# A change to a kernel

A Trainium2 kernel in raw Bass. Each change is traced through the code before it is run; then its result is given, and at the end why.

## The inputs

From the reference program:

~~~python
D_MODEL = 1024
BATCH = 1
SEQ = 256
DEPTH = 1
CHUNK = 64
Q_BLOCK = 128
N_MEM = 256
MIX_WIDTH = D_MODEL
FOX_WIDTH = MIX_WIDTH // 2
HGRN_WIDTH = MIX_WIDTH - FOX_WIDTH
FOX_HEAD_DIM = 64
FOX_HEADS = FOX_WIDTH // FOX_HEAD_DIM
HGRN_KEY_DIM = 128
HGRN_HEADS = HGRN_WIDTH // HGRN_KEY_DIM
HGRN_VAL_DIM = HGRN_WIDTH // HGRN_HEADS
X_HEADS = 4
X_HEAD_DIM = D_MODEL // X_HEADS
D_FF = 4 * D_MODEL
EPS = 1e-6
SPLITS = (FOX_WIDTH, FOX_WIDTH, FOX_WIDTH, FOX_HEADS, HGRN_WIDTH, HGRN_WIDTH, HGRN_WIDTH, HGRN_WIDTH)
IN_COLS = sum(SPLITS)
MEM_TOKENS = 256
N_MEM_HEADS = 4
DH_MEM = 128
MEM_WIDTH = N_MEM_HEADS * DH_MEM
N_DIFF_HEADS = 8
DH_DIFF = 64
DIFF_Q_WIDTH = N_DIFF_HEADS * 2 * DH_DIFF
DIFF_V_WIDTH = N_DIFF_HEADS * 2 * DH_DIFF
POOL_WINDOWS = (2, 4, 8, 16)
POOL_GROUPS = len(POOL_WINDOWS)
POOL_GROUP_WIDTH = 128
POOL_WIDTH = POOL_GROUPS * POOL_GROUP_WIDTH
N_BRANCHES = 3
D_FF_2 = 2816
CONV_WIDTH = 3
NORM_EPS = 1e-6
_drawn_inputs = setup_inputs
def setup_inputs(seed=0):
    out = dict(first_inputs(seed))
    for name, value in second_inputs(seed + 1).items():
        if name != "x":
            out[name + "_2"] = value
    return out
def setup_inputs(seed=0):
    import zlib
    import numpy as np
    out = dict(_drawn_inputs(seed))
    spreads = {}
    factors = {'norm_mix_g': 2.892,
     'hgrn_lb_logits': 8.0,
     'hgrn_norm_g': 5.323,
     'norm_x_g': 8.0,
     'norm_mem_g': 8.0,
     'lambda_q1_2': 64.0,
     'lambda_k1_2': 3.225,
     'lambda_q2_2': 22.04,
     'norm_mem_2': 8.0,
     'conv_b_2': 3.411,
     'norm_ff_g': 8.0,
     'lambda_k2_2': 8.0,
     'subln_g_2': 8.0,
     'pool_scale_2': 8.0}
    for name, (base, spread) in spreads.items():
        noise = np.random.default_rng([zlib.crc32(name.encode()), seed]).standard_normal(out[name].shape)
        drawn = base * np.exp(spread * noise) if base else spread * noise
        out[name] = __import__('jax').numpy.asarray(drawn.astype(out[name].dtype))
    for name, factor in factors.items():
        out[name] = (out[name] * factor).astype(out[name].dtype)
    return out
~~~

## The kernel

This version passes the check below. Parts that the changes do not touch are left out, as marked.

~~~python
from contextlib import ExitStack
import concourse.bass as bass
from concourse import mybir
F32 = mybir.dt.float32
F32R = mybir.dt.float32r
U32 = mybir.dt.uint32
BF16 = mybir.dt.bfloat16
ALU = mybir.AluOpType
ACT = mybir.ActivationFunctionType
AX = mybir.AxisListType.X
P = 128
D = 1024
KT = D // P
T = 256
TT = T // P
# ... lines 16 to 21 left out
RING = 3
SLAB = 2048
NEG = -1e30
EPS = 1e-6
# ... lines 26 to 29 left out
PAD = 16
def plan(w):
    slabs, first = [], {}
    def cols(name, wt, c0, n, nk=8, c=256, evac="act", k0=0):
        first[name] = len(slabs)
        for j in range(n):
            ap = wt[k0 * P:(k0 + nk) * P, c0 + j * c:c0 + (j + 1) * c].rearrange("(k p) c -> p k c", p=P)
            slabs.append(("T", ap, nk, c, evac))
    def half(name, wt, c0, n, evac="act"):
        first[name] = len(slabs)
# ... lines 40 to 43 left out
    def rows(name, wt, n, evac="dve"):
        first[name] = len(slabs)
# ... lines 46 to 48 left out
    wi = w["w_in"]
# ... lines 50 to 61 left out
    rows("wo", w["w_out"], 4)
    cols("xq", w["w_xq"], 0, 4)
    rows("xo", w["w_xo"], 4)
# ... lines 65 to 76 stand in the diff
    rows("w3", w["w_out_2"], 4)
    first["cv"] = len(slabs)
# ... lines 79 to 83 left out
def two_blocks(nc, w, out):
# ... lines 85 to 88 left out
    slabs, first = plan(w)
    NS = len(slabs)
    act_evacs, dve_evacs, a, d = [], [], 0, 0
# ... lines 92 to 98 left out
    with ExitStack() as ctx:
        def sem(name):
            return ctx.enter_context(nc.semaphore(name))
# ... lines 102 to 111 left out
        xn = sb("xn", [P, TT, D])
        junk = sb("junk", [P, 512], BF16)
        kmT = sb("kmT", [P, 4, T])
        vm = sb("vm", [P, TT, 512])
        ident = sb("ident", [P, P])
        cols = sb("cols", [P, 256])
        negF = sb("negF", [P, T], F32R)
        pick = sb("pick", [P, FOX_H], F32R)
        dg = sb("dg", [P, TT, P])
        ss = sb("ss", [P, 10, 2, 2])
        rs = sb("rs", [P, 10, 2])
        half_neg = sb("half_neg", [P, 16])
        small = sb("small", [P, 64])
        mx = sb("mx", [P, 4, 4])
        nmx = sb("nmx", [P, 4, 4])
        den = sb("den", [P, 4, 4])
        rden = sb("rden", [P, 4, 4])
# ... lines 129 to 143 left out
                fs = sb("fs", [P, 2, 384], at=r1)
# ... lines 145 to 157 left out
            hid_hi = sb("hid_hi", [P, FF1 // P, T], F32R, at=r3)
            hid_lo = sb("hid_lo", [P, FF1 // P, T], F32R, at=r3)
            ru = sb("ru", [P, 512], at=r3)
            sq = sb("sq", [P, 512], at=r3)
            gbc = sb("gbc", [P, D], at=r3)
        with ExitStack() as r4:
            qdT = sb("qdT", [P, KT, T], at=r4)
            kdT = sb("kdT", [P, KT, T], at=r4)
            vd = sb("vd", [P, TT, D], at=r4)
            upad = sb("upad", [P, 4, PAD + T], at=r4)
            uw = sb("uw", [P, 2, PAD + T], at=r4)
            qmT = sb("qmT", [P, 4, T], at=r4)
            gates = sb("gates", [P, 24, T], at=r4)
            sb("gap_p", [P, 16], at=r4)
            phi = sb("phi", [P, 4, T], F32R, at=r4)
            plo = sb("plo", [P, 4, T], F32R, at=r4)
# ... lines 174 to 181 left out
            pw = sb("pw", [P, 4, P], at=r4)
# ... lines 183 to 193 left out
        tb = ctx.enter_context(nc.psum_tensor("tb", [P, 4, 512], F32))
        acc = ctx.enter_context(nc.psum_tensor("acc", [P, 2, TT, 512], F32))
# ... lines 196 to 203 stand in the diff
        x_in = [sem(f"x_in{q}") for q in range(4)]
        first_rows_in, piece_hi, piece_lo = sem("first_rows_in"), sem("piece_hi"), sem("piece_lo")
        piece_in = {(r, p): sem(f"piece_in{r}_{p}") for r in range(RING) for p in range(3)}
        spread_made, spread_kept, x_scaled = sem("spread_made"), sem("spread_kept"), sem("x_scaled")
        rows_in, lam_in, bias_in, mem_in, mem2_in = (sem(n) for n in "rows_in lam_in bias_in mem_in mem2_in".split())
        pw_in, gfin_in, gpost_in, gpost2_in, stored = (sem(n) for n in "pw_in gfin_in gpost_in gpost2_in stored".split())
        act_link, dve_link, pool_link = sem("act_link"), sem("dve_link"), sem("pool_link")
        warm_ready = sem("warm_ready")
# ... lines 212 to 218 stand in the diff
        fox = sems("fox", "scores read max exp p pt ptc pv pvhi pvlo")
        cr = sems("cr", "scores max exp p pt ptc pv pvhi pvlo")
        df = sems("df", "scores read max exp p pt ptc pv o")
        me = sems("me", "scores max exp p pt ptc pv pvhi pvlo")
        ffn = sems("ffn", "sq hi lo")
        pl = sems("pl", "ready mm hi lo")
        lamx, oss, ors, gx, gates_ready, h_ready, post_made = (
            sem(n) for n in "lamx oss ors gx gates_ready h_ready post_made".split())
# ... lines 227 to 241 stand in the diff
        pieces_before = {n: sum(PIECES[m] - 1 for m in PIECES if m < n) for n in PIECES}
# ... lines 243 to 257 stand in the diff
            else:
                engine.wait_ge(slab_done, n + 1)
# ... lines 260 to 285 left out
        def turn_steps(name, q):
            t, c = BY_HALF[q]
# ... lines 288 to 293 stand in the diff
        def lvl_view(t, m):
            half = 1 << (m - 1)
            return t.rearrange("p (g r u) -> p g r u", r=2, u=half)
        START = {"x": 16, "rec": 32, "h1": 16, "h2": 16, "x2": 16, "a": 16, "h4": 16}
        def home(room, name):
            return room[:, START[name]:START[name] + KT * T].rearrange("p (k t) -> p k t", k=KT)
        XHI = {n: home(xhi_room, n) for n in START}
        XLO = {n: home(xlo_room, n) for n in START}
        block = ctx.enter_context(nc.Block())
        @block.sync
        def _(sp):
            def load(n, src=None, wait=None):
# ... lines 306 to 308 left out
                dst, src = slab(raw, n, nk), ap if src is None else src
# ... lines 310 to 343 left out
            for n in names[1:]:
                sp.dma_start(fs[C[n]:C[n] + 8, 0, 0:P], w[n].rearrange("a (k p) -> (a k) p", p=P)).then_inc(rows_in, 16)
            for p in range(PIECES[RING]):
                load_piece(RING, p)
            sp.dma_start(fs[64:68, 0, 0:P], w["pool_scale_2"].rearrange("a (k p) -> (a k) p", p=P)).then_inc(rows_in, 16)
# ... lines 349 to 354 stand in the diff
            sp.dma_start(small[0:8, 59:60], w["fox_f_bias"].rearrange("a h -> h a"),
                         allow_slow_non_contiguous=True).then_inc(bias_in, 16)
            for i, n in enumerate(("lambda_q1_2", "lambda_k1_2", "lambda_q2_2", "lambda_k2_2")):
                sp.dma_start(fpt[:, 0, 64 * i:64 * i + 64], w[n].broadcast_to([P, 64])).then_inc(lam_in, 16)
# ... lines 359 to 377 left out
        def _(pool):
            count = [0]
            def link(ins):
                count[0] += 1
                ins.then_inc(pool_link, 1)
                pool.wait_ge(pool_link, count[0])
# ... lines 384 to 398 left out
            def diagonal(name, t):
# ... lines 400 to 406 stand in the diff
                for t in range(TT):
                    pool.wait_ge(nrm["ss"], SS[name] + 2 * t + 2)
                    link(pool.tensor_scalar(rs[:, k, t:t + 1], ss[:, k, t, 0:1], ss[:, k, t, 1:2], EPS, ALU.add, ALU.add))
                    pool.tensor_tensor(rs[:, k, t:t + 1], rs[:, k, t:t + 1], half_neg[:, 0:1], ALU.pow).then_inc(nrm["rs"], 1)
                    if name in DG:
                        diagonal(name, t)
            def scale_cross():
# ... lines 414 to 418 left out
                pool.tensor_scalar(rden[:, 0, 2:4], rs[:, k, :], -1.0, None, ALU.mult).then_inc(nrm["rs"], 2)
            def square_scale():
                k = NORM["h2"]
                pool.wait_ge(nrm["ss"], SS["h2"] + 4)
                link(pool.tensor_tensor(rs[:, k, :], ss[:, k, :, 0], ss[:, k, :, 1], ALU.add))
# ... lines 424 to 439 stand in the diff
                t = lvl[:, m - 1, :].rearrange("p (g r u) -> p g r u", r=2, u=half)[:, :, 1, :]
# ... lines 441 to 443 left out
            pool.sem_inc(consts_ready, 1)
# ... lines 445 to 472 left out
            pool.wait_ge(hg["ss"], 1)
            link(pool.tensor_scalar(small[:, 8:16], small[:, 0:8], 1.0 / P, EPS, ALU.mult, ALU.add))
            pool.tensor_tensor(small[:, 8:16], small[:, 8:16], half_neg[:, 0:8], ALU.pow).then_inc(hg["rs"], 1)
            scale_cross()
# ... lines 477 to 482 stand in the diff
            pool.memset(uw[:, :, 0:PAD], 0.0)
# ... lines 484 to 486 left out
            link(pool.iota(rcnt[:, :], [[1, PAD]], base=1, channel_multiplier=0, allow_small_or_imprecise_dtypes=True))
            select(ndist[:, 0:P], [[-1, P]], 0, 1, ALU.is_ge, NEG)
            select(ndist[:, 256:384], [[-1, P]], 0, 1, ALU.is_ge, NEG)
# ... lines 490 to 496 stand in the diff
                    dst = uw[:, b, :]
                    link(pool.tensor_tensor(dst[:, PAD:], src[:, PAD:], src[:, PAD - width:PAD + T - width], ALU.add))
                    src, width, b = dst, 2 * width, 1 - b
                n = win - 1
                dst = uw[:, b, :]
# ... lines 502 to 504 left out
            pool.sem_inc(pl["ready"], 1)
# ... lines 506 to 515 left out
        def _(pe):
            def mm3(o, a_hi, a_lo, b_hi, b_lo, start, stop):
                pe.matmul(o, a_hi, b_hi, start=start, stop=False)
                pe.matmul(o, a_hi, b_lo, start=False, stop=False)
                return pe.matmul(o, a_lo, b_hi, start=False, stop=stop)
# ... lines 521 to 523 left out
            def emptied(n):
                if slabs[n][4] == "act":
                    pe.wait_ge(act_emptied, act_evacs[n])
                else:
                    pe.wait_ge(dve_emptied, dve_evacs[n])
            def t_slab(n, hi, lo, bank, value=None, fresh=None):
                split_ready(n, value)
                nk = slabs[n][2]
                a_hi, a_lo = slab(whi, n, nk), low_slab(n, nk)
                for c in range(slabs[n][3] // P):
                    o = tb[:, bank + c // 2, (c % 2) * T:(c % 2) * T + T]
                    for k in range(nk):
                        if fresh and c == 0 and k % 2 == 0:
                            pe.wait_ge(fil["lo"], sum(FILL[fresh]) - 3 + k // 2)
                        last = mm3(o, a_hi[:, k, c * P:(c + 1) * P], a_lo[:, k, c * P:(c + 1) * P],
                                   hi[:, k, :], lo[:, k, :], k == 0, k == nk - 1)
                last.then_inc(slab_done, 1)
# ... lines 541 to 588 left out
            def turn(name, q):
# ... lines 590 to 592 left out
                t = BY_HALF[q][0]
                for _, g, bank, _ in turn_steps(name, q):
# ... lines 595 to 608 stand in the diff
            def first_slab(name, bank):
                n = TURNED[name] + 1
# ... lines 611 to 625 left out
            def filled(name):
                g0, n = FILL[name]
                pe.wait_ge(fil["hi"], g0 + n)
                pe.wait_ge(fil["lo"], g0 + n)
            def keep_clock(n, bank=tb[:, 3, 0:P]):
                for _ in range(n):
                    pe.transpose(bank, ident[:, :], ident[:, :])
# ... lines 633 to 673 left out
            for n in range(A, first["fv"]):
# ... lines 675 to 680 left out
                else:
                    t_slab(n, XHI["x"], XLO["x"], X_BANK[n])
# ... lines 683 to 689 stand in the diff
                                            ident[0:66, 0:66])
# ... lines 691 to 874 left out
            def t_loop(name, iters, fresh):
                n0 = first[name]
# ... lines 877 to 884 left out
            n0 = first["w1"] + 1
            with pe.Fori(0, 5) as i:
# ... lines 887 to 908 stand in the diff
                    emptied(first["kd"] + 3)
# ... lines 910 to 926 left out
            def diff_values(i):
# ... lines 928 to 933 left out
                pe.matmul(acc[:, 0, 1, P:T], dpt[:, T:384], vd[:, 1, v], start=False, stop=True).then_inc(df["pv"], 1)
            def mem_scores(i):
                if i:
# ... lines 937 to 942 stand in the diff
            def mem_transpose(i):
                pe.wait_ge(me["p"], i + 1)
                if i:
                    pe.wait_ge(me["ptc"], i)
# ... lines 947 to 951 left out
            def mem_values(i):
                pe.wait_ge(me["ptc"], i + 1)
                if i:
                    pe.wait_ge(me["pvlo"], i)
                for mt in range(TT):
# ... lines 957 to 965 stand in the diff
                if i < 8:
                    diff_scores(i)
                elif i == 8:
# ... lines 969 to 974 stand in the diff
                    pe.wait_ge(df["o"], 8)
                if 10 <= i <= 13:
# ... lines 977 to 989 stand in the diff
                if j:
                    emptied(first["ga"] + 10)
                    emptied(first["ga"] + 11)
                t_slab(first["pb"] + j, phi, plo, 2 - 2 * j)
            pe.wait_ge(gx, 1)
            fill_rows("a", xn)
            pe.wait_ge(me["pvlo"], 4)
            for j in range(2):
                emptied(first["pb"] + 1 - j)
                t_slab(first["mb"] + j, ohi, olo, 2 * j)
            filled("a")
            emptied(first["mb"])
# ... lines 1002 to 1020 left out
        def _(act):
            count = [0]
            def link(ins):
                count[0] += 1
                ins.then_inc(act_link, 1)
                act.wait_ge(act_link, count[0])
            def hi(n, value=None):
                if n >= NS:
                    return
                if value is None:
                    act.wait_ge(raw_landed[n % RING], landed[n])
                    if n >= RING:
                        act.wait_ge(slab_done, n - RING + 1)
                else:
                    act.wait_ge(raw_landed[n % RING], value[0])
                    act.wait_ge(slab_done, value[1])
                m = slabs[n][2] * slabs[n][3]
                act.activation(whi[:, n % RING, :m], raw[:, n % RING, :m], ACT.Copy).then_inc(hi_ready, 1)
            def loop_hi(i, n):
                hi(n, (i * (landed[n] - landed[n - RING]) + landed[n], i * RING + (n - RING + 1)))
            def empty(n, out, func=ACT.Copy, src=None, **kw):
                act.wait_ge(slab_done, n + 1)
                return act.activation(out, src, func, **kw)
            def tbank(n):
                return tb[:, n % 2, :]
            def sumsq(name, src, quarters=range(4), of=None, counted=None):
                k = NORM[name]
                for q in quarters:
# ... lines 1049 to 1055 stand in the diff
                    order = BY_HALF if name in TURNED else QUARTERS
                    t, c = order[q]
                    s = acc[:, c, t, :] if of is not None else quarter(src, q, order)
                    act.activation(junk[:, :], s, ACT.Square, scale=D ** -0.5, accum_out=ss[:, k, t, c:c + 1]).then_inc(nrm["ss"], 1)
            def fill(name, dst, gain, k0=0, shared=False):
                for count, g, cut in fill_steps(name):
                    act.wait_ge(fil["t"], count)
                    o = fill_bank(name, g).rearrange("p (k t) -> p k t", k=2)
                    for k in range(2):
                        kt = k0 + g * 2 + k
                        c = gain if shared else gain + kt
                        last = act.activation(dst[:, kt, cut], o[:, k, cut], ACT.Copy, scale=cols[:, c:c + 1])
                    last.then_inc(fil["hi"], 1)
            def turned(name, q, gain):
                for count, g, bank, cut in turn_steps(name, q):
                    act.wait_ge(fil["t"], count)
                    for k in range(2):
                        kt = 2 * g + k
                        last = act.activation(XHI[name][:, kt, cut], bank[:, k * P:k * P + P], ACT.Copy,
                                              scale=cols[:, gain + kt:gain + kt + 1])
                    last.then_inc(fil["hi"], 1)
# ... lines 1077 to 1285 left out
            n0 = first["w1"]
# ... lines 1287 to 1296 left out
            n0 = first["w2"]
            with act.Fori(0, 4) as i:
                for u in range(RING):
# ... lines 1300 to 1325 stand in the diff
                    act.wait_ge(df["max"], 2 * i + c + 1)
                    s = ds_[:, c, :]
# ... lines 1328 to 1339 left out
                last.then_inc(df["o"], 1)
            def mem_exp(i):
# ... lines 1342 to 1348 stand in the diff
                if i:
                    act.wait_ge(me["pv"], i)
                act.activation(mpt[:, :], acc[:, 1, 1, :], ACT.Copy).then_inc(me["ptc"], 1)
# ... lines 1352 to 1367 stand in the diff
                    mem_copy(i - 9)
                hi(n + RING)
# ... lines 1370 to 1373 left out
                if 10 <= i <= 13:
# ... lines 1375 to 1389 stand in the diff
            hi(first["pb"] + 1 + RING)
# ... lines 1391 to 1439 left out
        def _(dve):
            count = [0]
            def link(ins):
                count[0] += 1
                ins.then_inc(dve_link, 1)
                dve.wait_ge(dve_link, count[0])
            def lo(n, value=None):
                if n >= NS:
                    return
                dve.wait_ge(hi_ready, n + 1 if value is None else value)
                m = slabs[n][2] * slabs[n][3]
                dve.tensor_tensor(low(n), raw[:, n % RING, :m], whi[:, n % RING, :m].bitcast(F32),
                                  ALU.subtract).then_inc(lo_ready, 1)
            def loop_lo(i, n):
                lo(n, i * RING + (n + 1))
            def fill(name, dst_hi, dst, gain, k0=0, shared=False):
                for count, g, cut in fill_steps(name):
                    dve.wait_ge(fil["hi"], count)
                    o = fill_bank(name, g).rearrange("p (k t) -> p k t", k=2)
                    for k in range(2):
                        kt = k0 + g * 2 + k
                        c = gain if shared else gain + kt
                        last = dve.scalar_tensor_tensor(dst[:, kt, cut], o[:, k, cut], cols[:, c:c + 1],
                                                        dst_hi[:, kt, cut].bitcast(F32), ALU.mult, ALU.subtract)
                    last.then_inc(fil["lo"], 1)
            def tbank(n):
                return tb[:, n % 2, :]
            def turned(name, q, gain):
                for count, g, bank, cut in turn_steps(name, q):
                    dve.wait_ge(fil["hi"], count)
                    for k in range(2):
                        kt = 2 * g + k
                        last = dve.scalar_tensor_tensor(XLO[name][:, kt, cut], bank[:, k * P:k * P + P],
# ... lines 1473 to 1484 stand in the diff
                add(2)
                turned(name, 1, gain)
                add(3)
                dve.wait_ge(nrm["src"], SRC[name] + 4)
# ... lines 1489 to 1524 left out
            dve.wait_ge(cols_t, 2)
# ... lines 1526 to 1531 stand in the diff
                                   ALU.mult))
            dve.tensor_reduce(den[:, 3, 0:2], fpt[:, 1, 0:128].rearrange("p (a c) -> p a c", a=2), AX, ALU.add)\
# ... lines 1534 to 1737 left out
                dve.tensor_tensor(dst, sq[:, :], src_hi.bitcast(F32), ALU.subtract).then_inc(ffn["lo"], 1)
                dve.wait_ge(ffn["lo"], k)
            n0 = first["w1"]
# ... lines 1741 to 1751 left out
            n0 = first["w2"]
            with dve.Fori(0, 4) as i:
                for u in range(RING):
# ... lines 1755 to 1777 stand in the diff
                    if c == 0:
# ... lines 1779 to 1800 left out
            def mem_max(i):
# ... lines 1802 to 1808 stand in the diff
                for t in range(TT):
                    last = dve.tensor_scalar(ms[:, t * T:t * T + T], ms[:, t * T:t * T + T], rden[:, 2, t:t + 1], None, ALU.mult)
                last.then_inc(me["p"], 1)
            def mem_lo(i):
                dve.wait_ge(me["pvhi"], i + 1)
# ... lines 1814 to 1828 stand in the diff
                    mem_lo(i - 10)
# ... lines 1830 to 1837 left out
                if i == 10:
                    dve.wait_ge(ors, 1)
                    for t in range(TT):
# ... lines 1841 to 1851 stand in the diff
            def times_gate(n, bank, g, width):
                dve.wait_ge(slab_done, n + 1)
# ... lines 1854 to 1971 left out
~~~

## The check

Each version is built for the chip and then run in the instruction-level simulator with its race detector on. The run must end, and the outputs must be finite and agree with the reference within bounds. A version can fail by a data race, a semaphore race, a deadlock, NaN or inf, wrong values, a read of memory that it has not written, or a refusal by the build. The simulator fills memory that was never written with NaN and refuses most reads of bytes that still belong to an earlier tile. The race detector takes semaphore waits and drains, with what follows from them, as order. Queue order serves between TensorE's matmuls and transposes, except in the row-tile case below; on another engine it does not order a compute instruction's write after an earlier compute instruction's read, whatever the distance. It also counts as data races, when nothing orders them, two engines on one PSUM bank and 32-partition quadrant, reads included; two matmuls from different row tiles of one tiling mode into one bank and quadrant; and two Pool instructions in which different Q7 cores both read or both write the same 16 partitions, the cores being counted from each operand's start partition. A wait on an engine's compute instruction covers its earlier compute instructions. Most reads of SBUF or PSUM bytes last written under another tensor's name are refused, padding included.

## Change 1, to the kernel above

~~~diff
--- before.py
+++ after.py
@@ -65,12 +65,12 @@
     cols("w1", w["w1"], 0, 16)
     rows("w2", w["w2"], 16)
     wi = w["w_in_2"]
-    cols("qd", wi, 0, 4)
-    cols("kd", wi, 1024, 4)
+    cols("qd", wi, 0, 4, evac="dve")
+    cols("kd", wi, 1024, 4, evac="dve")
+    cols("up", wi, 3072, 2, evac="dve")
     rows("vd", wi[:, 2048:3072], 4, evac="act")
-    cols("up", wi, 3072, 2)
     cols("qm", wi, 3584, 2)
-    cols("ga", wi, 4096, 12)
+    cols("ga", wi, 4096, 12, evac="dve")
     cols("pb", w["w_pool_branch_2"], 0, 2, nk=4, c=512, evac="dve")
     cols("mb", w["w_mem_branch_2"], 0, 2, nk=4, c=512, evac="dve")
     cols("ab", w["w_attn_branch_2"], 0, 4, evac="dve")
@@ -196,8 +196,8 @@
         names = ["norm_mix_g", "norm_x_g", "norm_mem_g", "norm_ff_g", "norm_mix_pre_2", "norm_mem_2", "norm_ffn_pre_2"]
         C = {n: 8 * i + (8 if i else 0) for i, n in enumerate(names)}
         C["pool_scale_2"], C["lb"], C["hgrn_norm_g"], C["subln_g_2"], C["conv_b_2"] = 64, 8, 68, 69, 70
-        C["conv_w_2"] = 114
-        NC0, NCW = 114, 132
+        C["final_norm_g"], C["conv_w_2"] = 114, 122
+        NC0, NCW = 122, 132
         raw_landed = [sem(f"raw_landed{i}") for i in range(RING)]
         hi_ready, lo_ready, slab_done = sem("hi_ready"), sem("lo_ready"), sem("slab_done")
         act_emptied, dve_emptied = sem("act_emptied"), sem("dve_emptied")
@@ -212,7 +212,8 @@
         consts_ready, cols_t, cols_ready, lam_ready, lb_ready = (
             sem(n) for n in "consts_ready cols_t cols_ready lam_ready lb_ready".split())
         nrm = sems("nrm", "src ss rs dg")
-        part_done = sem("part_done")
+        part_done, gained_fin, factor_made, factor_kept = (
+            sem(n) for n in "part_done gained_fin factor_made factor_kept".split())
         fil = sems("fil", "t hi lo")
         hg = sems("hg", "ln sf sq qs d e z prod merged out sq2 ss rs rec rd gsig gg kk")
         fx = sems("fx", "z l F")
@@ -227,15 +228,15 @@
         mix = sems("mix", "f hi lo")
         cvs = sems("cvs", "base tap1 y gelu f hi lo")
         FILL, g0 = {}, 0
-        BY_TILE = ("x2", "h4")
+        BY_TILE = ("h4",)
         for name, n in (("x", 4), ("mem", 4), ("mem2", 4), ("rec", 2), ("h1", 8), ("h2", 8), ("x2", 8), ("a", 4), ("h4", 8)):
             FILL[name] = (g0, n)
             g0 += n
         NORM = {n: i for i, n in enumerate(["x", "mem", "mem2", "h1", "h2", "h3", "x2", "mix", "h4", "end"])}
-        SRC = {n: 4 * i for i, n in enumerate(["h1", "h2", "h3", "x2", "h4", "end"])}
+        SRC = {n: 4 * i for i, n in enumerate(["h1", "h2", "x2", "h4", "end"])}
         SS = {n: 4 * i for i, n in enumerate(["x", "mem", "mem2", "h1", "h2", "h3", None, "mix", "h4", "end"])}
         RS = {n: 2 * i for i, n in enumerate(["x", "mem", "mem2", "h1", "h2", "h3", "mix", "h4", "end"])}
-        DG = {n: 2 * i for i, n in enumerate(["mem", "mem2", "x2", "h4"])}
+        DG = {n: 2 * i for i, n in enumerate(["mem", "mem2", "h4"])}
         PIECES = {0: 4, 1: 4, 2: 2, 3: 2, 4: 2, 5: 2}
         X_BANK = {0: 0, 1: 1, 2: 2, 3: 0, 4: 1, 5: 0, 6: 1, 7: 0, 8: 1}
         BANK_BEFORE = {3: 0, 4: 1, 5: 3, 6: 4, 7: 5, 8: 6}
@@ -243,15 +244,15 @@
         lasts = [first["wo"] + 3, first["xo"] + 3, first["w2"] + 15, first["w3"] + 3, NS - 1]
         PARTS = {n: 3 * i for i, n in enumerate(lasts)}
         QUARTERS = [(t, c) for t in range(TT) for c in range(2)]
-        TURNED = {"h1": first["wo"] + 3, "h2": first["xo"] + 3}
+        TURNED = {"h1": first["wo"] + 3, "h2": first["xo"] + 3, "x2": first["w2"] + 15}
         BY_HALF = [(t, c) for c in range(2) for t in range(TT)]
         def fill_banks(n):
             return [n % 2, 2, 3, 1 - n % 2]
         BANKS = {"x": [3, 7, 2, 6], "mem": [2, 3, 6, 7], "mem2": [first["km"] % 2, 1 - first["km"] % 2, 4, 5], "rec": [2, 3],
-                 "x2": fill_banks(first["qd"]), "a": [4, 6, 5, 7],
+                 "a": [4, 6, 5, 7],
                  "h4": fill_banks(0)}
-        def src_count(name, q):
-            return SRC["h3"] + 2 * q + 1 + (name == "x2") if name in ("h3", "x2") else SRC[name] + q + 1
+        def x2_bank(n):
+            return (n - first["qd"]) % 4 if n < first["vd"] else n % 2
         def wait_quarter(engine, n, q):
             if q < 3:
                 engine.wait_ge(part_done, PARTS[n] + q + 1)
@@ -288,6 +289,8 @@
             return [(FILL[name][0] + 2 * q + j + 1, 2 * c + j, turn_bank(2 * q + j), slice(t * P, t * P + P)) for j in range(2)]
         def turn_bank(step):
             return tb[:, 2 + step % 4, :] if step % 4 < 2 else acc[:, 0, step % 2, :]
+        factor_r = dg[:, :, :].rearrange("p t c -> p (t c)")
+        both_r = dg[:, :, :].rearrange("p (a t) c -> p a (t c)", a=1).broadcast_to([P, 2, T])
         def quarter(t, q, order=QUARTERS):
             tt, c = order[q]
             return t[:, tt, c * 512:c * 512 + 512]
@@ -349,6 +352,7 @@
             sp.dma_start(fs[68:69, 0, 0:P], w["hgrn_norm_g"]).then_inc(rows_in, 16)
             sp.dma_start(fs[69:70, 0, 0:P], w["subln_g_2"]).then_inc(rows_in, 16)
             sp.dma_start(fs[70:114, 0, 0:P], w["conv_b_2"].rearrange("a (k p) -> (a k) p", p=P)).then_inc(rows_in, 16)
+            sp.dma_start(fs[114:122, 0, 0:P], w["final_norm_g"].rearrange("(k p) -> k p", p=P)).then_inc(rows_in, 16)
             cw = w["conv_w_2"].rearrange("a j (k p) -> (a j k) p", p=P)
             sp.dma_start(fs[0:66, 0, P:T], cw[0:66, :]).then_inc(rows_in, 16)
             sp.dma_start(fs[0:66, 0, T:384], cw[66:132, :]).then_inc(rows_in, 16)
@@ -400,7 +404,7 @@
                 if DG[name] and t == 0:
                     pool.wait_ge(fil["t"], sum(FILL[[m for m in DG if DG[m] == DG[name] - 2][0]]))
                 k = NORM[name]
-                pool.wait_ge(nrm["rs"], RS["h3" if name == "x2" else name] + t + 1)
+                pool.wait_ge(nrm["rs"], RS[name] + t + 1)
                 pool.tensor_scalar(dg[:, t, :], ident[:, :], rs[:, k, t:t + 1], None, ALU.mult).then_inc(nrm["dg"], 1)
             def rms(name):
                 k = NORM[name]
@@ -424,16 +428,25 @@
                 link(pool.tensor_scalar(rs[:, k, :], rs[:, k, :], EPS, None, ALU.add))
                 link(pool.tensor_tensor(rs[:, k, :], rs[:, k, :], half_neg[:, 0:2], ALU.pow))
                 pool.tensor_tensor(rs[:, k, :], rs[:, k, :], rs[:, k, :], ALU.mult).then_inc(nrm["rs"], 2)
+            def gain_fin():
+                pool.wait_ge(gfin_in, 16)
+                for q, (t, c) in enumerate(BY_HALF):
+                    pool.wait_ge(nrm["src"], SRC["x2"] + q + 1)
+                    pool.tensor_tensor(quarter(xn, q, BY_HALF), quarter(h, q, BY_HALF), gbc[:, c * 512:c * 512 + 512], ALU.mult)\
+                        .then_inc(gained_fin, 1)
             def rms_twice(name):
                 k = NORM[name]
-                for t in range(TT):
-                    pool.wait_ge(nrm["ss"], SS[name] + 4 * t + 4)
-                    m, both = rs[:, k, t:t + 1], rs[:, k + 1, t:t + 1]
-                    pool.tensor_tensor(both, ss[:, k + 1, t, 0:1], ss[:, k + 1, t, 1:2], ALU.add)
-                    link(pool.tensor_scalar(m, ss[:, k, t, 0:1], ss[:, k, t, 1:2], EPS, ALU.add, ALU.add))
-                    link(pool.tensor_scalar(both, m, EPS, both, ALU.mult, ALU.add))
-                    pool.tensor_tensor(rs[:, k:k + 2, t], rs[:, k:k + 2, t], half_neg[:, 0:2], ALU.pow).then_inc(nrm["rs"], 1)
-                    diagonal("x2", t)
+                pool.wait_ge(nrm["ss"], SS[name] + 8)
+                m, both, extra = rs[:, k, :], rs[:, k + 1, :], rden[:, 1, 2:4]
+                pool.tensor_tensor(both, ss[:, k + 1, :, 0], ss[:, k + 1, :, 1], ALU.add)
+                link(pool.tensor_tensor(m, ss[:, k, :, 0], ss[:, k, :, 1], ALU.add))
+                link(pool.tensor_scalar(m, m, EPS, None, ALU.add))
+                link(pool.tensor_scalar(extra, m, EPS, None, ALU.mult))
+                link(pool.tensor_tensor(both, both, extra, ALU.add))
+                pool.tensor_tensor(m, m, half_neg[:, 0:2], ALU.pow)
+                link(pool.tensor_tensor(both, both, half_neg[:, 0:2], ALU.pow))
+                pool.tensor_scalar(rden[:, 1, 2:4], both, P ** -0.5, None, ALU.mult)
+                pool.tensor_scalar(rden[:, 2, 2:4], both, -(P ** -0.5), None, ALU.mult).then_inc(nrm["rs"], 2)
             for m in range(1, 8):
                 half = 1 << (m - 1)
                 n = P // (2 * half)
@@ -477,6 +490,7 @@
             square_scale()
             pool.dma_start(gbc[:, :], w["final_norm_g"].rearrange("(a c) -> a c", a=1).broadcast_to([P, D])
                            ).then_inc(gfin_in, 16)
+            gain_fin()
             rms_twice("h3")
             pool.dma_start(pw[:, :, :], w["pool_w_2"][0].rearrange("g c d -> c g d")).then_inc(pw_in, 16)
             pool.memset(upad[:, :, 0:PAD], 0.0)
@@ -490,7 +504,7 @@
             link(pool.tensor_tensor(rcnt[:, :], rcnt[:, :], half_neg[:, :], ALU.pow))
             link(pool.tensor_tensor(rcnt[:, :], rcnt[:, :], rcnt[:, :], ALU.mult))
             pool.sem_inc(consts_ready, 1)
-            pool.wait_ge(act_emptied, act_evacs[first["up"] + 1])
+            pool.wait_ge(dve_emptied, dve_evacs[first["up"] + 1])
             for g, win in enumerate(POOL_W):
                 src, width, b = upad[:, g, :], 1, 0
                 while width < win:
@@ -595,14 +609,14 @@
                     for k in range(2):
                         last = pe.transpose(bank[:, k * P:k * P + P], h[:, t, (2 * g + k) * P:(2 * g + k + 1) * P], ident[:, :])
                     last.then_inc(fil["t"], 1)
-            def last_row_slab(name, hi, lo):
+            def last_row_slab(name, hi, lo, k0=6):
                 n = TURNED[name]
                 split_ready(n)
                 b_hi, b_lo = slab(whi, n, 2), low_slab(n, 2)
                 for q, (t, c) in enumerate(BY_HALF):
                     o, a, w = acc[:, c, t, :], slice(t * P, t * P + P), slice(c * 512, c * 512 + 512)
                     for k in range(2):
-                        last = mm3(o, hi[:, 6 + k, a], lo[:, 6 + k, a], b_hi[:, k, w], b_lo[:, k, w], False, k == 1)
+                        last = mm3(o, hi[:, k0 + k, a], lo[:, k0 + k, a], b_hi[:, k, w], b_lo[:, k, w], False, k == 1)
                     last.then_inc(part_done if q < 3 else slab_done, 1)
                     if q:
                         turn(name, q - 1)
@@ -683,7 +697,7 @@
                 if n == 2:
                     spread("x", acc[:, 1, 1, :])
                 if n == 3:
-                    pe.wait_ge(rows_in, 16 * 12)
+                    pe.wait_ge(rows_in, 16 * 13)
                     pe.transpose(tb[:, 3, 0:NC0], fs[0:NC0, 0, 0:P], ident[0:NC0, 0:NC0])
                     for i in range(2):
                         last = pe.transpose(tb[:, 3, NC0 + 66 * i:NC0 + 66 * i + 66], fs[0:66, 0, P * (i + 1):P * (i + 2)],
@@ -887,22 +901,28 @@
                 for u in range(RING):
                     pe.wait_ge(act_emptied, i * RING + (act_evacs[n0 + u] - RING))
                     t_slab(n0 + u, XHI["h2"], XLO["h2"], (u + 1) % RING, i * RING + (n0 + u + 1))
-            for j in range(16):
+            for j in range(15):
                 pe.wait_ge(ffn["lo"], j + 1)
                 row_slab(first["w2"] + j, hid_hi, hid_lo, 2 * j, 32)
             emptied(first["w1"] + 15)
-            keep_clock(30)
-            pe.wait_ge(nrm["src"], SRC["x2"] + 4)
-            fill_norm("x2", xn)
-            for n in range(first["qd"], first["vd"]):
-                if n >= first["qd"] + 2:
-                    emptied(n - 2)
-                elif n == first["qd"] + 1:
-                    filled("x2")
-                t_slab(n, XHI["x2"], XLO["x2"], n % 2, fresh=None if n > first["qd"] else "x2")
+            pe.wait_ge(ffn["lo"], 16)
+            last_row_slab("x2", hid_hi, hid_lo, 30)
+            first_slab("x2", x2_bank(first["qd"]))
+            filled("x2")
+            for n in range(first["qd"] + 1, first["vd"]):
+                if n >= first["qd"] + 4:
+                    emptied(n - 4)
+                t_slab(n, XHI["x2"], XLO["x2"], x2_bank(n))
+                if n == first["qd"] + 2:
+                    pe.wait_ge(nrm["rs"], RS["h3"] + 2)
+                    for t in range(TT):
+                        r = rs[:, NORM["x2"], t:t + 1].broadcast_to([P, P])
+                        last = pe.matmul(acc[:, 1, 1, t * P:t * P + P], r, ident[:, :], start=True, stop=True)
+                    last.then_inc(factor_made, 1)
             for j in range(4):
                 if j == 0:
-                    pe.wait_ge(dve_emptied, dve_evacs[first["w2"] + 15])
+                    emptied(first["qd"])
+                    pe.wait_ge(factor_kept, 1)
                 row_slab(first["vd"] + j, XHI["x2"], XLO["x2"], 2 * j, 8)
             def diff_scores(i):
                 if i == 0:
@@ -937,6 +957,7 @@
                     pe.wait_ge(me["exp"], i)
                 else:
                     emptied(first["qm"] + 1)
+                    pe.wait_ge(pl["lo"], 1)
                 for t in range(TT):
                     last = pe.matmul(acc[:, 1, 0, t * T:t * T + T], qmT[:, i, t * P:t * P + P], kmT[:, i, :], start=True, stop=True)
                 last.then_inc(me["scores"], 1)
@@ -957,9 +978,9 @@
                     last = pe.matmul(acc[:, 0, 1, 0:T], vm[:, mt, i * P:i * P + P], mpt[:, mt * T:mt * T + T],
                                      start=mt == 0, stop=mt == 1)
                 last.then_inc(me["pv"], 1)
-            for i in range(16):
-                n = first["up"] + i
-                emptied(n - 2 if i >= 2 else first["kd"] + 2 + i)
+            for i in range(14):
+                n = first["qm"] + i
+                emptied(n - 2 if i >= 2 else first["up"] + i)
                 t_slab(n, XHI["x2"], XLO["x2"], n % 2)
                 if 1 <= i <= 8:
                     diff_transpose(i - 1)
@@ -969,6 +990,12 @@
                     mem_scores(0)
                 if 1 <= i <= 8:
                     diff_values(i - 1)
+                if i == 2:
+                    pe.wait_ge(pw_in, 16)
+                    pe.wait_ge(pl["ready"], 1)
+                    for g in range(4):
+                        last = pe.matmul(acc[:, 1, g // 2, (g % 2) * T:(g % 2) * T + T], pw[:, g, :], upad[:, g, PAD:], start=True, stop=True)
+                    last.then_inc(pl["mm"], 1)
                 if 9 <= i <= 11:
                     mem_scores(i - 8)
                 if i == 10:
@@ -977,13 +1004,6 @@
                     mem_values(i - 10)
                 if 9 <= i <= 12:
                     mem_transpose(i - 9)
-                if i == 14:
-                    pe.wait_ge(me["pvlo"], 4)
-                    pe.wait_ge(pw_in, 16)
-                    pe.wait_ge(pl["ready"], 1)
-                    for g in range(4):
-                        last = pe.matmul(acc[:, 0, g // 2, (g % 2) * T:(g % 2) * T + T], pw[:, g, :], upad[:, g, PAD:], start=True, stop=True)
-                    last.then_inc(pl["mm"], 1)
             pe.wait_ge(pl["lo"], 1)
             pe.wait_ge(df["read"], 16)
             for j in range(2):
@@ -1049,7 +1069,7 @@
                     if of is not None:
                         wait_quarter(act, of, q)
                     elif name in SRC:
-                        act.wait_ge(nrm["src"], src_count(name, q))
+                        act.wait_ge(nrm["src"], SRC[name] + q + 1)
                     count = SS[name] + q if counted is None else counted
                     if count:
                         act.wait_ge(nrm["ss"], count)
@@ -1300,26 +1320,33 @@
                     loop_hi(i, n0 + u + RING)
             for j in range(12, 14):
                 hi(n0 + j + RING)
+            def square_sum(k, src, q, made, value, place):
+                t, c = BY_HALF[q]
+                act.wait_ge(made, value)
+                act.wait_ge(nrm["ss"], SS["h3"] + place)
+                act.activation(junk[:, :], quarter(src, q, BY_HALF), ACT.Square, scale=D ** -0.5,
+                               accum_out=ss[:, k, t, c:c + 1]).then_inc(nrm["ss"], 1)
+            hi(n0 + 14 + RING)
             for q in range(4):
-                sumsq("h3", h, [q], counted=SS["h3"] + 2 * q)
-                sumsq("x2", xn, [q], counted=SS["h3"] + 2 * q + 1)
-            fill("x2", XHI["x2"], C["norm_mix_pre_2"])
-            for j in (14, 15):
-                hi(n0 + j + RING)
-            for j in range(4):
-                n = first["qd"] + j
-                empty(n, qdT[:, 2 * j:2 * j + 2, :], ACT.Copy, tbank(n), scale=0.125).then_inc(act_emptied, 1)
-                hi(n + RING)
-            for j in range(4):
-                n = first["kd"] + j
-                empty(n, kdT[:, 2 * j:2 * j + 2, :], ACT.Copy, tbank(n)).then_inc(act_emptied, 1)
+                turned("x2", q, C["norm_mix_pre_2"])
+            hi(n0 + 15 + RING)
+            for q in range(4):
+                square_sum(NORM["h3"], h, q, nrm["src"], SRC["x2"] + q + 1, q)
+            for q in range(4):
+                square_sum(NORM["x2"], xn, q, gained_fin, q + 1, 4 + q)
+            hi(first["qd"] + RING)
+            hi(first["qd"] + 1 + RING)
+            act.wait_ge(factor_made, 1)
+            act.activation(factor_r, acc[:, 1, 1, 0:T], ACT.Copy).then_inc(factor_kept, 1)
+            for n in range(first["qd"] + 2, first["vd"]):
                 hi(n + RING)
             for j in range(4):
                 n = first["vd"] + j
                 if j == 3:
                     act.wait_ge(slab_done, n + 1)
-                    act.activation(vd[:, 0, :], acc[:, :, 0, :], ACT.Copy)
-                    act.activation(vd[:, 1, :], acc[:, :, 1, :], ACT.Copy).then_inc(act_emptied, 1)
+                    for t in range(TT):
+                        last = act.activation(vd[:, t, :], acc[:, :, t, :], ACT.Copy, scale=rs[:, NORM["x2"], t:t + 1])
+                    last.then_inc(act_emptied, 1)
                 hi(n + RING)
             def diff_exp(i):
                 for c in range(2):
@@ -1342,7 +1369,7 @@
                 act.wait_ge(me["max"], i + 1)
                 for t in range(TT):
                     last = act.activation(ms[:, t * T:t * T + T], acc[:, 1, 0, t * T:t * T + T], ACT.Exp,
-                                          bias=nmx[:, 2, t:t + 1], scale=P ** -0.5, accum_out=den[:, 2, t:t + 1])
+                                          bias=nmx[:, 2, t:t + 1], scale=rden[:, 1, 2 + t:3 + t], accum_out=den[:, 2, t:t + 1])
                 last.then_inc(me["exp"], 1)
             def mem_copy(i):
                 act.wait_ge(me["pt"], i + 1)
@@ -1352,16 +1379,10 @@
             def mem_hi(i):
                 act.wait_ge(me["pv"], i + 1)
                 act.activation(ohi[:, i, :], acc[:, 0, 1, 0:T], ACT.Copy).then_inc(me["pvhi"], 1)
-            for i in range(16):
-                n = first["up"] + i
+            for i in range(14):
+                n = first["qm"] + i
                 if i < 2:
-                    dst = upad[:, 2 * i:2 * i + 2, PAD:]
-                    empty(n, dst, ACT.Copy, tbank(n).rearrange("p (k t) -> p k t", k=2)).then_inc(act_emptied, 1)
-                elif i < 4:
-                    empty(n, qmT[:, 2 * i - 4:2 * i - 2, :], ACT.Copy, tbank(n)).then_inc(act_emptied, 1)
-                else:
-                    empty(n, gates[:, 2 * i - 8:2 * i - 6, :], ACT.Copy if i < 12 else ACT.Sigmoid,
-                          tbank(n)).then_inc(act_emptied, 1)
+                    empty(n, qmT[:, 2 * i:2 * i + 2, :], ACT.Copy, tbank(n)).then_inc(act_emptied, 1)
                 if 1 <= i <= 8:
                     diff_copy(i - 1)
                 if 9 <= i <= 12:
@@ -1375,15 +1396,18 @@
                     mem_hi(i - 10)
                 if 8 <= i <= 11:
                     mem_exp(i - 8)
-                if i >= 12:
-                    s = gates[:, 4 * (i - 12):4 * (i - 11), :]
-                    act.wait_ge(act_emptied, act_evacs[first["ga"] + 7])
+                if i >= 10:
+                    s = gates[:, 4 * (i - 10):4 * (i - 9), :]
+                    act.wait_ge(dve_emptied, dve_evacs[first["ga"] + 7])
+                    act.activation(s, s, ACT.Sigmoid)
+                    s = gates[:, 2 * i - 4:2 * i - 2, :]
+                    act.wait_ge(dve_emptied, dve_evacs[n])
                     act.activation(s, s, ACT.Sigmoid).then_inc(gates_ready, 1)
-                if i == 14:
+                if i == 2:
                     act.wait_ge(pl["mm"], 1)
                     for g in range(4):
                         c = C["pool_scale_2"] + g
-                        last = act.activation(phi[:, g, :], acc[:, 0, g // 2, (g % 2) * T:(g % 2) * T + T], ACT.Copy, scale=cols[:, c:c + 1])
+                        last = act.activation(phi[:, g, :], acc[:, 1, g // 2, (g % 2) * T:(g % 2) * T + T], ACT.Copy, scale=cols[:, c:c + 1])
                     last.then_inc(pl["hi"], 1)
             hi(first["pb"] + RING)
             fill("a", XHI["a"], C["subln_g_2"], shared=True)
@@ -1473,12 +1497,16 @@
                                                         cols[:, gain + kt:gain + kt + 1],
                                                         XHI[name][:, kt, cut].bitcast(F32), ALU.mult, ALU.subtract)
                     last.then_inc(fil["lo"], 1)
-            def residual(name, gain):
+            def residual(name, gain, scale=None):
                 def add(q):
                     wait_quarter(dve, TURNED[name], q)
                     t, c = BY_HALF[q]
                     hq = quarter(h, q, BY_HALF)
-                    dve.tensor_tensor(hq, acc[:, c, t, :], hq, ALU.add).then_inc(nrm["src"], 1)
+                    if scale is None:
+                        dve.tensor_tensor(hq, acc[:, c, t, :], hq, ALU.add).then_inc(nrm["src"], 1)
+                    else:
+                        dve.scalar_tensor_tensor(hq, acc[:, c, t, :], scale[:, t:t + 1], hq, ALU.mult, ALU.add)\
+                            .then_inc(nrm["src"], 1)
                 add(0)
                 add(1)
                 turned(name, 0, gain)
@@ -1526,6 +1554,8 @@
             dve.tensor_copy(cols[:, 16:NC0 + NCW], tb[:, 3, 16:NC0 + NCW]).then_inc(cols_ready, 1)
             dve.wait_ge(cols_ready, 2)
             dve.tensor_scalar(cols[:, 69:70], cols[:, 69:70], 1.0 - LAM_INIT, None, ALU.mult)
+            pre, fin = C["norm_mix_pre_2"], C["final_norm_g"]
+            dve.tensor_tensor(cols[:, pre:pre + 8], cols[:, pre:pre + 8], cols[:, fin:fin + 8], ALU.mult)
             dve.wait_ge(lam_in, 64)
             lam = fpt[:, 0, 0:256].rearrange("p (a b c) -> p a b c", a=2, b=2)
             link(dve.tensor_tensor(fpt[:, 1, 0:128].rearrange("p (a c) -> p a c", a=2), lam[:, :, 0, :], lam[:, :, 1, :],
@@ -1755,23 +1785,39 @@
                     loop_lo(i, n0 + u + RING)
             for j in range(12, 14):
                 lo(n0 + j + RING)
-            dve.wait_ge(gfin_in, 16)
             dve.wait_ge(nrm["rs"], RS["h2"] + 2)
-            for q in range(4):
-                wait_quarter(dve, n0 + 15, q)
-                t, c = QUARTERS[q]
-                dve.scalar_tensor_tensor(quarter(h, q), acc[:, c, t, :], rs[:, NORM["h2"], t:t + 1], quarter(h, q), ALU.mult,
-                                         ALU.add).then_inc(nrm["src"], 1)
-                dve.wait_ge(nrm["src"], SRC["h3"] + 2 * q + 1)
-                dve.tensor_tensor(quarter(xn, q), quarter(h, q), gbc[:, c * 512:c * 512 + 512], ALU.mult).then_inc(nrm["src"], 1)
-            dve.sem_inc(dve_emptied, 1)
-            fill("x2", XHI["x2"], XLO["x2"], C["norm_mix_pre_2"])
+            residual("x2", C["norm_mix_pre_2"], rs[:, NORM["h2"], :])
             for j in (14, 15):
                 lo(n0 + j + RING)
+            def scaled(n, out, scale=None):
+                dve.wait_ge(slab_done, n + 1)
+                b = tb[:, x2_bank(n), :].rearrange("p (k t) -> p k t", k=2)
+                if scale is None:
+                    dve.tensor_tensor(out, b, both_r, ALU.mult).then_inc(dve_emptied, 1)
+                else:
+                    dve.scalar_tensor_tensor(out, b, scale, both_r, ALU.mult, ALU.mult).then_inc(dve_emptied, 1)
+            for n in range(first["qd"], first["qd"] + 2):
+                lo(n + RING)
+            dve.wait_ge(nrm["rs"], RS["h3"] + 2)
             for t in range(TT):
                 last = dve.tensor_scalar(h[:, t, :], xn[:, t, :], rs[:, NORM["h3"], t:t + 1], None, ALU.mult)
             last.then_inc(h_ready, 1)
-            for n in range(first["qd"], first["up"]):
+            dve.wait_ge(factor_kept, 1)
+            n = first["qd"]
+            dve.scalar_tensor_tensor(qdT[:, 0, :], tb[:, x2_bank(n), 0:T], 0.125, factor_r, ALU.mult, ALU.mult)
+            dve.scalar_tensor_tensor(qdT[:, 1, :], acc[:, 1, 0, 0:T], 0.125, factor_r, ALU.mult, ALU.mult)\
+                .then_inc(dve_emptied, 1)
+            for j in range(1, 4):
+                lo(first["qd"] + j + 1 + RING)
+                scaled(first["qd"] + j, qdT[:, 2 * j:2 * j + 2, :], 0.125)
+            for j in range(4):
+                if j:
+                    lo(first["kd"] + j + RING)
+                scaled(first["kd"] + j, kdT[:, 2 * j:2 * j + 2, :])
+            for j in range(2):
+                lo(first["up"] + j + RING)
+                scaled(first["up"] + j, upad[:, 2 * j:2 * j + 2, PAD:])
+            for n in range(first["vd"], first["qm"]):
                 lo(n + RING)
             def diff_mask(i):
                 for c in range(2):
@@ -1802,7 +1848,7 @@
                 dve.wait_ge(me["scores"], i + 1)
                 src = acc[:, 1, 0, :].rearrange("p (t m) -> p t m", t=2)
                 link(dve.tensor_reduce(mx[:, 2, 0:2], src, AX, ALU.max))
-                dve.tensor_scalar(nmx[:, 2, 0:2], mx[:, 2, 0:2], -(P ** -0.5), None, ALU.mult).then_inc(me["max"], 1)
+                dve.tensor_tensor(nmx[:, 2, 0:2], mx[:, 2, 0:2], rden[:, 2, 2:4], ALU.mult).then_inc(me["max"], 1)
             def mem_norm(i):
                 dve.wait_ge(me["exp"], i + 1)
                 link(dve.reciprocal(rden[:, 2, 0:2], den[:, 2, 0:2]))
@@ -1814,15 +1860,17 @@
                 dve.tensor_tensor(olo[:, i, :], acc[:, 0, 1, 0:T], ohi[:, i, :].bitcast(F32), ALU.subtract)\
                     .then_inc(me["pvlo"], 1)
             o16 = xn[:, :, :].rearrange("p t (h e) -> p t h e", h=8)
-            for i in range(16):
+            for i in range(14):
                 if 1 <= i <= 8:
-                    lo(first["up"] + i - 1 + RING)
+                    lo(first["qm"] + i - 1 + RING)
                 if i < 8:
                     diff_mask(i)
                 if 8 <= i <= 11:
                     mem_max(i - 8)
+                if i >= 2:
+                    scaled(first["qm"] + i, gates[:, 2 * i - 4:2 * i - 2, :])
                 if i >= 8:
-                    lo(first["up"] + i + RING)
+                    lo(first["qm"] + i + RING)
                 if i < 8:
                     diff_combine(i)
                 if 10 <= i <= 13:
@@ -1841,11 +1889,11 @@
                         r = small[:, 32 + 8 * t:40 + 8 * t].rearrange("p (h a) -> p h a", a=1).broadcast_to([P, 8, P])
                         last = dve.tensor_tensor(o16[:, t], o16[:, t], r, ALU.mult)
                     last.then_inc(gx, 1)
-                if i == 14:
+                if i == 3:
                     dve.wait_ge(pl["hi"], 1)
                     for g in range(4):
                         c = C["pool_scale_2"] + g
-                        last = dve.scalar_tensor_tensor(plo[:, g, :], acc[:, 0, g // 2, (g % 2) * T:(g % 2) * T + T], cols[:, c:c + 1],
+                        last = dve.scalar_tensor_tensor(plo[:, g, :], acc[:, 1, g // 2, (g % 2) * T:(g % 2) * T + T], cols[:, c:c + 1],
                                                         phi[:, g, :].bitcast(F32), ALU.mult, ALU.subtract)
                     last.then_inc(pl["lo"], 1)
             gt = gates[:, :, :].rearrange("p k t -> p (k t)")
~~~

### Trace

1. Hunks in order.
 - Plan: qd, kd, up and ga become "dve" evacuations, and up moves ahead of vd.
 - Columns: C["final_norm_g"]=114, conv_w_2=122, NC0=122.
 - Semaphores gained_fin, factor_made and factor_kept are added.
 - BY_TILE, SRC, DG and TURNED: x2 becomes a turned norm; x2_bank is added.
 - factor_r and both_r are views of dg.
 - SP: one more rows_in load.
 - Pool: diagonal, gain_fin (writes xn), rms_twice (writes rs, rden[:,1,2:4], rden[:,2,2:4]), and a wait on dve_emptied for up.
 - PE: last_row_slab k0; rows_in 16*13; w2 tail, x2 slabs, factor matmul into acc[:,1,1]; mem_scores(0) wait on pl lo; main loop of 14 trips; pool matmul moved to i==2 in acc[:,1]; block i==14 removed.
 - ACT: squares, factor copy, scaled vd, mem_exp scale, gates, phi at i==2.
 - DVE: residual with scale, cols gain, scaled evacuations, mem_max, plo at i==3.

2. Columns. NC0+NCW = 122+132 = 254 fits cols [P,256] and one 512-wide bank. `fs[114:122,0,0:P]` takes the 8 new rows. The 13th load matches `16 * 13`. `cols[:, pre:pre+8]` times `fin` follows `dve.wait_ge(cols_ready, 2)`. Closed.

3. Algebra. With m = mean(h²)+eps, the second norm of h·m^-0.5·g is h·g/sqrt(mean((hg)²)+eps·m). rms_twice forms `both + extra` with extra = EPS·m, and each dependent Pool step is linked. XHI["x2"] holds h·g·pre without the row factor. q, k, up and gates take it from factor_r along the columns, vd from `scale=rs[...]`, and qm through rden[:,1,2:4] (and its negative for the maximum). The matmul of broadcast rs against ident gives out[m,n]=rs[n], as needed. Values hold.

4. Does gain_fin write xn or read h too early? Each quarter waits `nrm["src"], SRC["x2"]+q+1`, which follows the DVE add. ACT squares xn after gained_fin. DVE rewrites h only after RS["h3"]+2, which follows ACT's eight ss increments and so covers Pool's and ACT's reads. PE's transposes of h are covered because `turned` waited on fil hi. gbc's last read precedes rs, and r4 writes on DVE follow rs; the upad memset on Pool follows linked steps. Ordered.

5. Evacuation counts. The old explicit `dve.sem_inc(dve_emptied, 1)` for w2+15 is gone. The tail of residual (lines 1489 on) is left out, and it already serves wo+3 and xo+3, also rows evacuated by DVE. Nothing printed contradicts the count. The DVE order qd, kd, up, ga agrees with slab order.

6. x2 slabs. qd+0..3 use banks 0..3, kd the same, up banks 0 and 1. n=qd+1: bank 1 is free after emptied(w1+15). qd+2 and qd+3 use banks 2 and 3 after `filled("x2")`. kd waits emptied(qd). Ring: ACT issues hi(qd+3), hi(qd+4) after slabs qd and qd+1, before factor_made, and PE has done qd, qd+1, qd+2 by then. DVE lo(qd+7), before scaled(qd+3), needs slab qd+4, which needs only emptied(qd). lo(qd+10) needs slab qd+7, which needs emptied(qd+3), already issued. No cycle.

7. Banks at the handover. qm+i uses n%2 but waits for emptied(up+i); could the parity be opposite? lo(vd+3) is issued on DVE after scaled(up+1), since DVE runs lo(up+1+RING)=lo(vd+2), then scaled(up+1), then lo(vd+3). PE's split_ready for vd+3 thus covers both up evacuations. Parity does not matter.

8. Factor bank and vd. acc[:,1,1] is written after filled("x2"), hence after add(3). vd waits emptied(qd) (DVE's read of acc[:,1,0]) and factor_kept. Closed.

9. Pool branch. At i==2 PE writes acc[:,1,0..1]; vd's ACT reads precede the ACT diff work PE has already waited on. ACT reads at i==2, DVE at i==3 after pl hi. The next writer printed is mem_scores(0) at i==8, gated by `pe.wait_ge(pl["lo"], 1)`. That wait closes it. The banks of diff_scores are in omitted lines; the later wait on df["read"] before tb banks 2 and 3 suggests those.

10. Gates. i=2..13 fills gates[0:24]. At i=10..13 ACT waits for ga+7 (gates 14:16) and for n itself before each in-place sigmoid. gates_ready still reaches 4.

11. The removed i==14 block held three waits on PE: me["pvlo"]≥4, pw_in and pl["ready"]. The last two moved to i==2. The first did not move ahead of its consumer. What did it guard? mem_values writes `acc[:, 0, 1, 0:T]`; ACT's mem_hi reads that bank (`ohi[:, i, :]`), and DVE's mem_lo reads it again before incrementing pvlo. The last, head 3, is written at PE i=13, read by ACT and DVE in their i=13 trips.

12. Next PE writer of that bank: after the loop, `fill_rows("a", xn)` with BANKS["a"] = [4, 6, 5, 7]. Banks 0 to 3 are tb, so 4 to 7 are the four banks of acc, and acc[:,0,1] is among them whatever their order. The remaining `pe.wait_ge(me["pvlo"], 4)` stands after fill_rows, there for ohi/olo as operands.

13. Does another wait cover mem_lo(3)?
 - pl lo: DVE i==3. df["read"] 16: diff heads only.
 - split_ready(pb): lo(qm+14), DVE i=11. split_ready(pb+1): lo(qm+15), i=12.
 - emptied(ga+11): scaled(qm+13) at DVE i=13, which stands before mem_lo(3) in the same trip.
 - gx: DVE i==10.
 None follows mem_lo(3). ACT's mem_hi(3) is not covered either: hi(pb+1) is ACT i=12, and scaled(qm+13) waits only on slab_done.

14. Could fill_rows itself hold the wait? Its body is left out. The old version placed pvlo≥4 before the pool matmul in acc[:,0,*], and pl lo stood before the fill, so the fill relied on outer waits; a memory-head wait inside it is not shown.

15. Consequence: PE transposes into acc[:,0,1], partitions 0-127, while DVE's mem_lo(3) (and ACT's mem_hi(3)) read it with nothing ordering them. The Trainium skill's PSUM page says two engines on one bank and quadrant at once collide, reads included, and that guarding goes by bank. The two pb slabs in between give time but no order.

16. Weighing: values, the ring and the other banks close on the printed lines. The one open place is the lost pvlo wait ahead of fill_rows("a"), an ordering gap present on every schedule. Forecast: the race detector reports a PSUM data race between PE's fill for "a" and the last memory head's reads of acc[:,0,1].

Verdict before the run: it fails with a data race (chance of passing: 10 in 100).

### Result

The version failed with a data race.

~~~text
PsumBankConflict: PSUM bank conflict (core 0): PE WRITE(acc) and the earlier Activation READ(acc) both use PSUM bank 5, partitions 0-31, and nothing orders them: the earlier instruction is Activation instruction #448 and engine PE is only synchronized with Activation instructions through #444.
Prior Instruction I-6868 : ACT Activation wait:S[me_pv]>=4 out=[dt.float32r@ohi_set+768:[[1024, 128], [1, 256]]] in=[dt.float32@acc_set+512:[[2048, 128], [1, 256]], 0, 1, 0] func=ActivationFunctionType.Copy  update:S[me_pvhi]++1
Current Instruction I-4946 :  PE Matmult out=[dt.float32@acc_set+512:[[2048, 128], [1, 128]]] in=[dt.float32@ident_set:[[128, 128], [1, 128]], dt.float32@xn_set+512:[[2048, 128], [1, 128]]] start_tensor_calc=True stop_tensor_calc=True is_transpose=True tile_size=(128, 128) tile_position=(0, 0) 
~~~

## Trying a fix

Steps 11 to 15 found this fault: bank 5 is `acc[:, 0, 1]`, Activation instruction #448 with `S[me_pv]>=4` is `mem_hi(3)`, and PE, synchronized only through #444, transposes `xn` there. The `me["pvlo"]` wait must precede `fill_rows("a", xn)`, covering `mem_lo(3)` too.

~~~diff
--- before.py
+++ after.py
@@ -1013,6 +1013,6 @@
                 t_slab(first["pb"] + j, phi, plo, 2 - 2 * j)
             pe.wait_ge(gx, 1)
+            pe.wait_ge(me["pvlo"], 4)
             fill_rows("a", xn)
-            pe.wait_ge(me["pvlo"], 4)
             for j in range(2):
                 emptied(first["pb"] + 1 - j)
~~~

The fourth `me["pvlo"]` increment follows `mem_lo(3)`, which waits for `mem_hi(3)`, so both reads of bank 5 end before the fill writes it. Both need only PE's trip 13, already issued, so no cycle appears. No count or space changes. The remaining risk is a fault later in the order, likely in left-out gate or branch lines, such as the wait for the sigmoid rows. That risk looks modest. Chance of passing: 87 in 100.

The patched version passed the check.

The run confirms that the check finds no fault once the wait stands before the fill; the patched version was not run on a chip. The patch cures the fault. It holds back the whole fill, though only the group in bank 5 writes the bank that `mem_hi(3)` and `mem_lo(3)` read; the body of `fill_rows`, where a narrower wait would stand, is left out. The moved wait still serves `ohi` and `olo`. The printed lines show no other place to mend.

## Why change 1 failed

The message reports two engines on one bank and its partitions with no order between them. The Trainium skill's PSUM page gives the rule: two engines on one bank and quadrant at once collide, reads included, with error 1004 and mostly wrong read data. Before the change, the wait in the `i == 14` block gave this order. A chip is exposed too; whether the two overlap in time there was not run.

The trace in hindsight. Steps 11 to 13 decided it and hold: the lost wait, the banks of the fill, and the covering waits recounted one by one. Steps 13 and 15 named both readers; the message names the Activation read, and the pair of PE and DVE is not shown by the run. Steps 5, 9 and 14 rested on left-out lines: the residual tail, the banks of diff_scores, and the body of fill_rows. The patched version, which differs from the failing one only in the place of one wait, settles the first two doubts for the check: the dve_emptied count holds and the pool branch's banks are free. The failing run settles the third: fill_rows holds no wait of its own that covers this read.

To carry over. When a block is moved earlier or removed, list each wait it held and find every later access that leaned on it, PSUM writes included; a wait kept further down for operands does not guard a bank written before it.
